# A change to a kernel

A Trainium2 kernel in raw Bass. Each change is traced through the code before it is run; then its result is given, and at the end why.

## The inputs

From the reference program:

~~~python
D_MODEL = 1024
BATCH = 1
SEQ = 1024
DEPTH = 1
HG_HEADS = 8
HG_KEY = 128
HG_VAL = D_MODEL // HG_HEADS
HG_FDIM = HG_HEADS * HG_KEY
HG_VDIM = HG_HEADS * HG_VAL
HG_CHUNK = 64
ATT_GROUPS = ((128, 1), (512, 4), (2048, 16))
N_GROUPS = 3
ATT_HEADS = 8
ATT_HEAD_DIM = 64
ATT_DIM = ATT_HEADS * ATT_HEAD_DIM
ROPE_THETA = 10000.0
N_BRANCH = 2
NORM_EPS = 1e-6
IN_SIZES = (HG_FDIM, HG_FDIM, HG_VDIM, HG_VDIM, 3 * N_GROUPS * ATT_DIM, ATT_DIM, N_BRANCH * D_MODEL)
IN_COLS = HG_FDIM * 2 + HG_VDIM * 2 + 3 * N_GROUPS * ATT_DIM + ATT_DIM + N_BRANCH * D_MODEL
IN_SPLITS = (HG_FDIM, 2 * HG_FDIM, 2 * HG_FDIM + HG_VDIM, 2 * HG_FDIM + 2 * HG_VDIM,
             2 * HG_FDIM + 2 * HG_VDIM + 3 * N_GROUPS * ATT_DIM,
             2 * HG_FDIM + 2 * HG_VDIM + 3 * N_GROUPS * ATT_DIM + ATT_DIM)
kernel_name = "hybrid_hgrn2_dilated_attn_gated_merge"
_drawn_inputs = setup_inputs
def setup_inputs(seed: int = 0) -> dict:
    key = jax.random.key(seed)
    ks = jax.random.split(key, 12)
    x = jax.random.normal(ks[0], (BATCH, SEQ, D_MODEL), jnp.float32)
    offsets = jax.random.randint(ks[1], (BATCH, 1), 0, 4096, dtype=jnp.int32)
    positions = offsets + jnp.arange(SEQ, dtype=jnp.int32)[None, :]
    norm_w = 1.0 + 0.02 * jax.random.normal(ks[2], (DEPTH, D_MODEL), jnp.float32)
    w_in = jax.random.normal(ks[3], (DEPTH, D_MODEL, IN_COLS), jnp.float32) * D_MODEL ** -0.5
    lb_logits = 0.5 * jax.random.normal(ks[4], (DEPTH + 1, HG_FDIM), jnp.float32)
    hgrn_norm_w = 1.0 + 0.02 * jax.random.normal(ks[5], (DEPTH, HG_VAL), jnp.float32)
    w_branch_a = jax.random.normal(ks[6], (DEPTH, HG_VDIM, D_MODEL), jnp.float32) * HG_VDIM ** -0.5
    w_branch_b = jax.random.normal(ks[7], (DEPTH, ATT_DIM, D_MODEL), jnp.float32) * ATT_DIM ** -0.5
    w_out = jax.random.normal(ks[8], (DEPTH, D_MODEL, D_MODEL), jnp.float32) * D_MODEL ** -0.5
    final_norm_w = 1.0 + 0.02 * jax.random.normal(ks[9], (D_MODEL,), jnp.float32)
    return {"x": x, "positions": positions, "norm_w": norm_w, "w_in": w_in, "lb_logits": lb_logits,
            "hgrn_norm_w": hgrn_norm_w, "w_branch_a": w_branch_a, "w_branch_b": w_branch_b,
            "w_out": w_out, "final_norm_w": final_norm_w}
def setup_inputs(seed=0):
    import zlib
    import numpy as np
    out = dict(_drawn_inputs(seed))
    spreads = {}
    factors = {'norm_w': 5.93, 'lb_logits': 3.166, 'hgrn_norm_w': 23.616, 'final_norm_w': 8.113}
    for name, (base, spread) in spreads.items():
        noise = np.random.default_rng([zlib.crc32(name.encode()), seed]).standard_normal(out[name].shape)
        drawn = base * np.exp(spread * noise) if base else spread * noise
        out[name] = __import__('jax').numpy.asarray(drawn.astype(out[name].dtype))
    for name, factor in factors.items():
        out[name] = (out[name] * factor).astype(out[name].dtype)
    return out
~~~

## The kernel

This version passes the check below. Parts that the changes do not touch are left out, as marked.

~~~python
import numpy as np
from contextlib import ExitStack
import concourse.bass as bass
from concourse import mybir
P = 128
D_MODEL = 1024
SEQ = 1024
KT = D_MODEL // P
HEADS = 8
NB = SEQ // P
HALF = SEQ // 2
GROUPS = 3
DILATIONS = (1, 4, 16)
PAIRS = 4
EDIM = 64
HG_CHUNKS = 6
AT_CHUNKS = 10
N_HG = HEADS * HG_CHUNKS
N_AT = PAIRS * AT_CHUNKS
N_IN = N_HG + N_AT
LEVELS = (64, 32, 16, 8, 4, 2)
EPS = 1e-6
NEG = -1e30
ROPE_THETA = 10000.0
TINY = 2.0 ** -64
# ... lines 26 to 40 left out
def shape_constants():
# ... lines 42 to 44 left out
    level[0] = np.tile((s == 2 * c) | (s == 2 * c + 1), (1, 2))
    level[1] = np.tile(s == 2 * c, (1, 2))
    for j, span in enumerate(LEVELS[2:]):
        t = (c // span) * 2 * span + span + c % span
        level[j + 2] = np.tile((t // (2 * span) == s // (2 * span)) & (s % (2 * span) < span), (1, 2))
    i = np.arange(P)[None, :]
    own = np.where(i >= s, 0.0, NEG)
    after = np.where(s >= i, 0.0, NEG)
# ... lines 53 to 59 left out
    col = np.stack([np.tile(inv, 4), sign, np.full(P, EPS), np.full(P, 1.0 / P)], 1).astype(np.float32)
# ... lines 61 to 67 left out
def build(nc, d, out):
    f32, f32r, bf16 = mybir.dt.float32, mybir.dt.float32r, mybir.dt.bfloat16
    u8, i32 = mybir.dt.uint8, mybir.dt.int32
    ACT = mybir.ActivationFunctionType
    ALU = mybir.AluOpType
    AX = mybir.AxisListType
    ctx = ExitStack()
    with ctx:
        sem = lambda name: ctx.enter_context(nc.semaphore(name))
        top = [0]
        def place(name, shape, dt=f32):
            n = int(np.prod(shape[1:])) * {f32: 4, f32r: 4, i32: 4, bf16: 2, u8: 1}[dt]
            t = nc.alloc_sbuf_tensor_at(name, shape, dt, offset=top[0])
            top[0] += (n + 31) // 32 * 32
            assert top[0] <= nc.sbuf_usable_end // 32 * 32, (name, top[0])
            return t
# ... lines 84 to 87 left out
        w_stage = [place(f"w_stage{s}", [P, KT, P]) for s in range(2)]
        w_hi_at = top[0]
        w_hi = [place(f"w_hi{s}", [P, KT, P], f32r) for s in range(2)]
        w_lo = [place(f"w_lo{s}", [P, KT, P], f32r) for s in range(2)]
# ... lines 92 to 189 left out
        z_ps = [ctx.enter_context(nc.psum_tensor(f"z_ps{s}", [P, HALF], f32)) for s in range(2)]
        pa, pb, pc = (ctx.enter_context(nc.psum_tensor(n, [P, 2, HALF], f32)) for n in ("pa", "pb", "pc"))
        gate_d = nc.dram_tensor("gate_d", [2, HEADS, P, SEQ], f32).ap()
        o_a_d = nc.dram_tensor("o_a_d", [HEADS, P, SEQ], f32).ap()
        o_b_d = nc.dram_tensor("o_b_d", [PAIRS, P, SEQ], f32).ap()
        m_d = nc.dram_tensor("m_d", [PAIRS, 2 * GROUPS * NB, P], f32).ap()
# ... lines 196 to 200 left out
        w_loaded = [sem(f"w_loaded{s}") for s in range(2)]
        w_hi_done, w_lo_done = sem("w_hi_done"), sem("w_lo_done")
        z_made = [sem(f"z_made{s}") for s in range(2)]
        z_taken = [sem(f"z_taken{s}") for s in range(2)]
        mask_done = sem("mask_done")
# ... lines 206 to 225 left out
        br_loaded = [sem(f"br_loaded{s}") for s in range(4)]
        br_hi_done, br_lo_done = sem("br_hi_done"), sem("br_lo_done")
        g_loaded = [sem(f"g_loaded{s}") for s in range(2)]
        ya_done, yb_done, mg_sum, mg_hi_done, mg_lo_done = sem("ya_done"), sem("yb_done"), sem("mg_sum"), sem("mg_hi_done"), sem("mg_lo_done")
# ... lines 230 to 233 left out
        oss_done, orms_done, ors2_done, out_done = sem("oss_done"), sem("orms_done"), sem("ors2_done"), sem("out_done")
        out_stored = sem("out_stored")
        block = ctx.enter_context(nc.Block())
        ACT_SQUARES, DVE_SQUARES = (0, 2, 6, 7), (1, 3, 4, 5)
        first = lambda i: isinstance(i, int) and i == 0
        def value(eng, v):
            return v if isinstance(v, int) else eng.to_reg(v)
        UNITS = [(g, h, m) for g in range(GROUPS) for h in range(2) for m in range(4 if g < 2 else 2)]
        N_UNITS = len(UNITS)
        UNIT_SLOTS = {2: (0, 1, 2), 3: (3, 4, 5), 4: (6, 7), 5: (8, 9), 6: (10, 11), 7: (12, 13), 8: (14, 15),
                      9: (16, 17), 10: (18, 19)}
        SUM_AFTER = [1, 3, 5, 7, 9, 11, 13, 15, 16, 17, 18, 19]
        SUM_SLOTS = {3: (0,), 4: (1,), 5: (2,), 6: (3,), 7: (4,), 8: (5,), 9: (6,), 10: (7, 8), 11: (9, 10), 12: (11,)}
        N_SUMS = len(SUM_AFTER)
        ROPE_STEPS = 22
        MASKS = 10
        N_BR = HEADS + PAIRS
        N_UNIT_HG = 2 + len(LEVELS)
        MAX_SLOTS = {8 + u: ((u // 4, u % 4),) for u in range(8)} | {16: ((2, 0), (2, 1))}
        N_MAX = 2 * GROUPS * NB
        max_count = lambda u: 2 * u if u <= 16 else 32 + 4 * (u - 16)
        def out_stage(c):
            return out_stages[c if c < 6 else c - 6][:]
        max_bank = lambda g, m: pc if (g, m) == (2, 1) else pa
        def unit_keys(g, m):
            if g == 0:
                return [(c, 256 * (c - 2 * m), 2 if c < NB - 1 else 1) for c in (2 * m, 2 * m + 1)]
            if g == 1:
                return [(2 * m, 0, 2), (2 * m + 1, 256, 1)]
            return [(4 * m + c, P * c, 1) for c in range(4)]
        def max_queries(g, m):
            if g == 2:
                return [(4 * m + c, P * c, False) for c in range(4)]
            return [(c, 256 * (c % 2), c > 0 if g == 0 else c % 2 == 1) for c in (2 * m, 2 * m + 1)]
        def by_residue(ap, g):
            return ap.rearrange("p (i r) -> p r i", r=DILATIONS[g])
        @block.sync
        def _(sp):
            def load_w(n, s, src):
                sp.dma_start(w_stage[s][:, 0:src.shape[1], :], src).then_inc(w_loaded[s], 16)
            def load_x(t):
                sp.dma_start(x_in[:, t, :], d["x"][P * t:P * (t + 1), :]).then_inc(x_loaded[t], 16)
            sp.dma_start(lb_in[:], d["lb_logits"]).then_inc(lb_loaded, 16)
# ... lines 277 to 293 left out
            def hgrn(i, prev, cur):
                for c in range(HG_CHUNKS):
                    if cur:
                        n = i * HG_CHUNKS + c
                        split = value(sp, n + 1)
                        sp.wait_ge(const_in, 32)
                        sp.wait_ge(w_lo_done, split)
                        sp.dma_start(w_stage[c % 2][:], d["w_in"][bass.ds(n + 2, 1)].rearrange("a p k c -> (a p) k c")).then_inc(w_loaded[c % 2], 16)
                    if prev and c == 1:
                        taken = value(sp, i * HG_CHUNKS)
# ... lines 304 to 318 left out
            with sp.Fori(1, HEADS) as i:
                hgrn(i, True, True)
            def load_stage(n, s):
                if isinstance(n, int) and n >= N_IN:
                    n -= N_IN
                    if n < 16:
                        src = d["w_a"][n // 2] if n % 2 == 0 else d["w_b"][n // 2]
                    else:
                        src = d["w_out"][n - 16]
                    sp.dma_start(w_stage[s][:, 0:src.shape[1], :], src).then_inc(w_loaded[s], 16)
                else:
                    sp.dma_start(w_stage[s][:], d["w_in"][bass.ds(n, 1)].rearrange("a p k c -> (a p) k c")).then_inc(w_loaded[s], 16)
            def attention(i, prev, cur):
                for c in range(AT_CHUNKS):
                    n = N_HG + i * AT_CHUNKS + c
                    if cur:
                        split = value(sp, n + 1)
                        sp.wait_ge(const_in, 32)
                        sp.wait_ge(w_lo_done, split)
                        load_stage(n + 2, c % 2)
                    if first(i) and c == 1:
                        for s in range(2):
                            sp.wait_ge(z_taken[s], N_HG)
                        sp.dma_start(gate_d[1, HEADS - 1], gate[1][:]).then_inc(gate_stored[1], 16)
                        sp.wait_ge(lvl_made, N_UNIT_HG * HEADS)
                    if first(i) and c == 4:
                        sp.wait_ge(oa_done, HEADS)
                        sp.dma_start(o_a_d[HEADS - 1], o_a[:]).then_inc(oa_stored, 16)
                    if cur and c == 9:
                        if first(i):
                            sp.wait_ge(oa_stored, 16 * HEADS)
                            for s in range(2):
                                sp.wait_ge(gate_stored[s], 16 * HEADS)
                        maxed = value(sp, i + 1)
                        sp.wait_ge(const_in, 32)
                        sp.wait_ge(mt_taken, maxed)
                        sp.dma_start(m_d[bass.ds(i, 1)].rearrange("a m q -> (a m) q"), m_t[:]).then_inc(m_stored, 16)
                        stored, normed = value(sp, 16 * i + 16), value(sp, 2 * i)
                        sp.wait_ge(const_in, 32)
                        sp.wait_ge(m_stored, stored)
                        if prev:
                            sp.wait_ge(ob_done, normed)
                        sp.dma_start(m_rows[:], m_d[bass.ds(i, 1)].rearrange("a (h g b) q -> (a h) g (b q)", h=2, g=GROUPS)).then_inc(m_loaded, 16)
                    if cur and 1 <= c <= 6:
                        taken, rotated = value(sp, n), value(sp, i * 6 + c - 1)
                        sp.wait_ge(const_in, 32)
                        for s in range(2):
                            sp.wait_ge(z_taken[s], taken)
                        if c > 1 or not first(i):
                            sp.wait_ge(rope_sum, rotated)
                        for q in range(4):
                            o = q ^ 1
                            sp.dma_start(z_swap[32 * q:32 * q + 32, :], zz[(c - 1) % 2][32 * o:32 * o + 32, :]).then_inc(swapped, 16)
                    if prev and cur and c == 8:
                        done = value(sp, 2 * i)
                        sp.wait_ge(const_in, 32)
                        sp.wait_ge(ob_done, done)
                        sp.dma_start(o_b_d[bass.ds(i - 1, 1)].rearrange("a p t -> (a p) t"), o_b[:]).then_inc(ob_stored, 16)
            attention(0, False, True)
            with sp.Fori(1, PAIRS - 1) as i:
                attention(i, True, True)
            attention(PAIRS - 1, True, True)
            sp.wait_ge(rope_sum, 6 * PAIRS)
            for t in range(N_BR - 1):
                if t >= 4:
                    sp.wait_ge(br_lo_done, t - 3)
                src = o_a_d[t] if t < HEADS else o_b_d[t - HEADS]
                sp.dma_start(br_in[t % 4][:], src).then_inc(br_loaded[t % 4], 16)
            sp.wait_ge(br_lo_done, N_BR - 1)
            for j in range(KT):
                n = N_IN + 2 * j
                for c in range(2):
                    if j:
                        sp.wait_ge(mg_sum, 2 * j)
                    sp.dma_start(g_in[c][:], gate_d[c, j]).then_inc(g_loaded[c], 16)
                    sp.wait_ge(w_lo_done, n + c + 1)
                    load_stage(n + c + 2, c)
            def load_out(c):
                sp.dma_start(out_stage(c), d["w_out"][c]).then_inc(wo_loaded[c - 2], 16)
            def load_y(t):
                sp.dma_start(yy[:, t, :], d["x"][P * t:P * (t + 1), :]).then_inc(y_loaded[t], 16)
            for c in (6, 7):
                sp.wait_ge(w_lo_done, N_IN + 16 + c - 5)
                load_out(c)
            for s in range(2):
                sp.wait_ge(z_made[s], N_IN + 16)
            load_y(0)
            for c in range(2, 6):
                load_out(c)
                if c % 2:
                    load_y(c // 2)
            for t in range(3, NB):
                load_y(t)
            sp.wait_ge(mg_lo_done, 2 * KT)
            sp.dma_start(fnw[:], d["final_norm_w"].to_broadcast([P, D_MODEL])).then_inc(fnw_loaded, 16)
            for t in range(NB):
                sp.wait_ge(out_done, t + 1)
                sp.dma_start(out[P * t:P * (t + 1), :], yy[:, t, :]).then_inc(out_stored, 16)
            sp.wait_ge(out_stored, 16 * NB)
        @block.gpsimd
        def _(pool):
# ... lines 420 to 422 left out
            for n in range(2):
                pool.wait_ge(w_hi_done, n + 1)
                nc.gpsimd.tensor_tensor(w_lo[n][:], w_stage[n][:], w_hi[n][:].bitcast(f32), ALU.subtract).then_inc(w_lo_done, 1)
            steps = [0]
            def link(ins):
                steps[0] += 1
                ins.then_inc(rope_step, 1)
                pool.wait_ge(rope_step, steps[0])
# ... lines 431 to 449 left out
            for s, dst in ((0, sin_t), (1, cos_t)):
                link(nc.gpsimd.tensor_scalar(turns[:], cos_t[:], 1.0 / two_pi, 0.25 * s, ALU.mult, ALU.add))
                link(nc.gpsimd.tensor_scalar(turns[:], turns[:], magic, magic, ALU.add, ALU.subtract))
                for n, part_of_turn in enumerate(parts):
                    link(nc.gpsimd.tensor_scalar(less[:], turns[:], -part_of_turn, None, ALU.mult))
# ... lines 455 to 463 left out
            nc.gpsimd.memset(vb[:], 1.0).then_inc(k_dupped, 1)
            with pool.Fori(0, PAIRS) as i:
                for g in range(2):
                    for h in range(2):
# ... lines 468 to 470 left out
                        pool.wait_ge(k_dupped, copied)
                        own, other = slice(EDIM * h, EDIM * (h + 1)), slice(EDIM * (1 - h), EDIM * (2 - h))
                        nc.gpsimd.tensor_copy(k_dup[g][h][other, :], k_dup[g][h][own, :].bitcast(f32)).then_inc(k_dupped, 1)
        @block.tensor
        def _(pe):
            def x_transpose(u):
                k, hf = u % KT, u // KT
                if u >= 4:
                    pe.wait_ge(h_lo_done, u - 3)
                for t in range(4):
                    last = nc.tensor.transpose((pa, pb)[u // 2 % 2][:, u % 2, P * t:P * (t + 1)],
                                               x_in[:, 4 * hf + t, P * k:P * (k + 1)], ident[:])
                last.then_inc(xt_made, 1)
            pe.wait_ge(const_in, 32)
            for hf in range(2):
                t = slice(HALF * hf, HALF * (hf + 1))
                pe.wait_ge(xn_done, 4 * hf + 4)
                for k in range(4):
                    x_transpose(KT * hf + k)
                pe.wait_ge(w_lo_done, 1)
                for k in range(KT):
                    pe.wait_ge(h_lo_done, KT * hf + k + 1)
# ... lines 493 to 495 left out
                    if k < 4:
                        x_transpose(KT * hf + k + 4)
                last.then_inc(z_made[hf], 1)
            def project(n, s, hf):
                if hf == 0:
                    pe.wait_ge(w_lo_done, n + 1)
                pe.wait_ge(z_taken[hf], n)
                t = slice(HALF * hf, HALF * (hf + 1))
                for k in range(KT):
                    nc.tensor.matmul(z_ps[hf][:], w_hi[s][:, k, :], h_hi[:, k, t], start=k == 0, stop=False)
                    nc.tensor.matmul(z_ps[hf][:], w_hi[s][:, k, :], h_lo[:, k, t], start=False, stop=False)
                    last = nc.tensor.matmul(z_ps[hf][:], w_lo[s][:, k, :], h_hi[:, k, t], start=False, stop=k == KT - 1)
                last.then_inc(z_made[hf], 1)
            def level_product(i, j):
                dst = pb[:, j % 2, :]
# ... lines 511 to 577 left out
            def hgrn(i, prev, cur):
                for slot in range(2 * HG_CHUNKS):
                    if cur:
                        if not first(i) or slot >= 2:
                            project(i * HG_CHUNKS + slot // 2, slot // 2 % 2, slot % 2)
                        hgrn_cur(i, slot)
                    if prev:
                        hgrn_tail(i, slot)
# ... lines 586 to 606 left out
            def scores_t(i, u):
# ... lines 608 to 627 left out
                for blk, at, n in units:
# ... lines 629 to 633 left out
                    nc.tensor.matmul(dst, k_dup[g][h][:, ks], q_st[g][h][:, qs], start=False, stop=False)
                    nc.tensor.matmul(dst, k_lo[g][rows, ks], q_st[g][h][rows, qs], start=False, stop=False)
                    row = shift[:, qs]
                    if g == 1:
# ... lines 638 to 656 left out
            def attention(i, prev, cur):
                for slot in range(2 * AT_CHUNKS):
                    c = slot // 2
                    if cur:
                        project(N_HG + i * AT_CHUNKS + c, c % 2, slot % 2)
                    if first(i):
                        hgrn_tail(HEADS, slot)
                        if slot == 6:
                            pe.wait_ge(on_done, HEADS)
                    if prev:
                        for u in UNIT_SLOTS.get(slot, ()):
                            scores_t(i, u)
                            if u:
                                weighted(i, u - 1)
                        if slot == 11:
                            weighted(i, N_UNITS - 1)
                    if not cur:
                        for hf in range(2):
                            if 3 <= slot < 7:
                                branch(0, 0, hf, (slot - 3,))
                            elif slot == 12:
                                branch(0, 0, hf, (4, 5, 6, 7))
                            elif slot == 13:
                                branch(0, 1, hf, (0, 1, 2))
                    if cur:
                        for g, m in MAX_SLOTS.get(slot, ()):
                            for h in range(2):
                                maxima(i, g, m, h)
                    if cur and slot == 17:
                        maxed, summed = value(pe, i * N_MAX + N_MAX), value(pe, i * N_SUMS)
                        pe.wait_ge(const_in, 32)
                        pe.wait_ge(mx_taken, maxed)
                        if prev:
                            pe.wait_ge(ob_taken, summed)
                        nc.tensor.transpose(pc[0:2 * GROUPS * NB, 0, 0:P], m_all[:], ident[:]).then_inc(mt_made, 1)
                    if cur and slot in (14, 16, 18):
                        g = (slot - 14) // 2
                        for s in range(2):
                            pe.wait_ge(z_taken[s], N_HG + i * AT_CHUNKS + 7 + g)
                        if g:
                            pe.wait_ge(av_taken, i * 6 + 2 * g)
                        for b in range(NB):
                            last = nc.tensor.transpose(pb[:, b // 4, P * (b % 4):P * (b % 4 + 1)], v_t[:, P * b:P * b + P], ident[:])
                        last.then_inc(avt_made, 1)
            def branch(j, b, hf, ks=None):
                n = N_IN + 2 * j + b
                src_hi, src_lo = ((oa_hi, oa_lo), (ob_hi, ob_lo))[b]
                kt = (HEADS, PAIRS)[b]
                t = slice(HALF * hf, HALF * (hf + 1))
                dst = z_ps[hf][:] if b == 0 else pa[:, hf, :]
                for k in ks or range(kt):
                    if j == 0:
                        pe.wait_ge(br_lo_done, HEADS * b + k + 1)
                    if k == 0:
                        pe.wait_ge(w_lo_done, n + 1)
                        pe.wait_ge(z_taken[hf], n - b if j == 0 else n - 1)
                    nc.tensor.matmul(dst, w_hi[b][:, k, :], src_hi[:, k, t], start=k == 0, stop=False)
                    nc.tensor.matmul(dst, w_hi[b][:, k, :], src_lo[:, k, t], start=False, stop=False)
                    last = nc.tensor.matmul(dst, w_lo[b][:, k, :], src_hi[:, k, t], start=False, stop=k == kt - 1)
                if k == kt - 1 and (j, b) != (1, 0):
                    last.then_inc(z_made[hf], 2 if (j, b) == (0, 1) else 1)
            pe.wait_ge(mask_done, MASKS)
            attention(0, False, True)
            with pe.Fori(1, PAIRS - 1) as i:
                attention(i, True, True)
            attention(PAIRS - 1, True, True)
            attention(PAIRS, True, False)
            for hf in range(2):
                branch(1, 0, hf)
            for hf in range(2):
                branch(0, 1, hf, (PAIRS - 1,))
            for j in range(1, KT):
                for b in range(2):
                    for hf in range(2):
                        if (j, b) != (1, 0):
                            branch(j, b, hf)
            def out_product(dst, t, w_h, w_l, cols, ks=range(KT)):
                tt = slice(P * t, P * t + P)
                for k in ks:
                    nc.tensor.matmul(dst, mg_hi[:, k, tt], w_h[:, k, cols], start=k == 0, stop=False)
                    nc.tensor.matmul(dst, mg_hi[:, k, tt], w_l[:, k, cols], start=False, stop=False)
                    last = nc.tensor.matmul(dst, mg_lo[:, k, tt], w_h[:, k, cols], start=False, stop=k == KT - 1)
                return last
            quarter = slice(0, 2 * P)
            pe.wait_ge(w_lo_done, N_IN + 18)
            pe.wait_ge(mg_lo_done, 2 * KT - 2)
            qa_bank = (z_ps[0][:, quarter], z_ps[1][:, quarter], pb[:, 0, quarter], pb[:, 1, quarter])
            for t in range(4):
                if t < 2:
                    pe.wait_ge(z_taken[t], N_IN + 16)
                out_product(qa_bank[t], t, wq_hi, wq_lo, quarter, range(KT - 1))
            pe.wait_ge(mg_lo_done, 2 * KT - 1)
            for t in range(NB):
# ... lines 750 to 753 left out
                out_product(qa_bank[t % 4], t, wq_hi, wq_lo, quarter, range(KT - 1 if t < 4 else 0, KT)).then_inc(qa_made, 1)
            pe.wait_ge(w_lo_done, N_IN + 22)
            pe.wait_ge(ob_taken, N_SUMS * PAIRS)
            for t in range(NB):
                dst = (pc, pa, pb)[t % 3]
                if t == 2:
                    pe.wait_ge(qa_taken, NB)
                if t >= 3:
                    pe.wait_ge(pb_taken, 2 * t - 4)
                out_product(dst[:, 0, :], t, oa_hi, oa_lo, slice(2 * P, 6 * P)).then_inc(pb_made, 1)
                if t == 0:
                    pe.wait_ge(w_lo_done, N_IN + 24)
                out_product(dst[:, 1, 0:2 * P], t, oa_hi, oa_lo, slice(6 * P, 8 * P)).then_inc(pb_made, 1)
        @block.scalar
        def _(act):
# ... lines 769 to 773 left out
            def square(t):
                act.wait_ge(x_loaded[t], 16)
                if t:
                    act.wait_ge(ss_act, ACT_SQUARES.index(t))
                nc.scalar.activation(x_sq[:], x_in[:, t, :], ACT.Square, accum_out=x_ss[:, t:t + 1]).then_inc(ss_act, 1)
            def normalise(hf):
                ts = slice(4 * hf, 4 * hf + 4)
                act.wait_ge(ss_act, 2 * hf + 2)
                act.wait_ge(ss_dve, 2 * hf + 2)
                nc.scalar.activation(x_rms[:, ts], x_ss[:, ts], ACT.Sqrt, scale=1.0 / D_MODEL, bias=col[:, 2:3]).then_inc(rms_done, 1)
                split_hi(hf, hf)
                act.wait_ge(rs_done, hf + 1)
                for t in (4 * hf + 3,):
                    nc.scalar.activation(x_in[:, t, :], x_in[:, t, :], ACT.Copy, scale=x_rs[:, t:t + 1]).then_inc(xn_done, 1)
            def take_x(u):
                k, hf = u % KT, u // KT
                act.wait_ge(xt_made, u + 1)
                nc.scalar.activation(h_hi[:, k, HALF * hf:HALF * (hf + 1)], (pa, pb)[u // 2 % 2][:, u % 2, :], ACT.Copy,
                                     scale=norm_w[:, k:k + 1]).then_inc(h_hi_done, 1)
            def split_hi(n, s):
                if not isinstance(n, int) or n >= 2:
                    act.wait_ge(z_made[1], n - 1)
                act.wait_ge(w_loaded[s], w_count(n, s))
                nc.scalar.activation(w_hi[s][:], w_stage[s][:], ACT.Copy).then_inc(w_hi_done, 1)
            def w_count(n, s):
                return 16 * (n // 2 + 1) if isinstance(n, int) else (n - s) * 8 + 16
            def take(n, hf, dst, func, **kw):
                act.wait_ge(z_made[hf], n + 1)
                nc.scalar.activation(dst[:, HALF * hf:HALF * (hf + 1)], z_ps[hf][:], func, **kw).then_inc(z_taken[hf], 1)
            square(0)
# ... lines 804 to 812 left out
            def level_exp(i, u):
                act.wait_ge(d_done, i * 7 + u + 1)
                nc.scalar.activation(ee[u % 2][:], dd[u % 2][:], ACT.Exp).then_inc(e_done, 1)
            def hgrn_cur(i, slot):
# ... lines 817 to 824 left out
                if slot == 6:
                    act.wait_ge(kt_made, i + 1)
                    for hf in range(2):
                        nc.scalar.activation(k_tok[:, 4 * hf:4 * hf + 4, :], pa[:, hf, :].rearrange("p (c k) -> p c k", k=P), ACT.Copy).then_inc(kt_taken, 1)
                if slot == 8:
                    act.wait_ge(vt_made, i + 1)
                    for hf in range(2):
                        nc.scalar.activation(vv[:, 4 * hf:4 * hf + 4, :], pa[:, hf, :].rearrange("p (c k) -> p c k", k=P), ACT.Copy).then_inc(v_taken, 1)
            def hgrn_tail(i, slot):
                if slot == 2:
# ... lines 835 to 872 left out
            def attention(i, prev, cur):
                for slot in range(2 * AT_CHUNKS):
# ... lines 875 to 891 left out
                    if cur and slot >= 5 and hf == 1 and slot <= 15:
# ... lines 893 to 896 left out
                        if j < 4:
                            for h in range(2):
                                rows = slice(EDIM * h, EDIM * (h + 1))
                                last = nc.scalar.activation((q_st, k_dup)[j % 2][j // 2][h][rows, :], roped[rows, :], ACT.Copy)
                            last.then_inc(qk_hi_done, 1)
                        else:
                            nc.scalar.activation(qk_hi[j % 2][:], qk_full[j % 2][:], ACT.Copy).then_inc(qk_hi_done, 1)
                    if cur and slot in (15, 17, 19):
                        g = (slot - 15) // 2
                        act.wait_ge(avt_made, i * 3 + g + 1)
                        for b in range(2):
                            dst = vb[:, g, 4 * b:4 * b + 4, :].rearrange("p c (x e) -> p c x e", e=EDIM)[:, :, 0:3:2, :]
                            nc.scalar.activation(dst, pb[:, b, :].rearrange("p (c x e) -> p c x e", c=4, x=2), ACT.Copy).then_inc(av_taken, 1)
                    if cur:
                        if c < 6:
                            if not first(i) or c >= 2:
                                act.wait_ge(rope_sum, i * 6 + c - 1)
                            take(n, hf, zz[c % 2], ACT.Copy, scale=0.125 if c % 2 == 0 else 1.0)
                        elif c < 9:
                            g = c - 6
                            act.wait_ge(z_made[hf], n + 1)
                            if hf == 0 and (g or prev):
                                act.wait_ge(avt_made, i * 3 + g)
                            if g == 0 and hf == 0 and prev:
# ... lines 921 to 923 left out
                            dst = v_t[:].rearrange("p (r i) -> p r i", r=r)[:, :, w * hf:w * (hf + 1)]
                            nc.scalar.activation(dst, z_ps[hf][:].rearrange("p (i r) -> p r i", r=r), ACT.Copy).then_inc(z_taken[hf], 1)
                        else:
                            if prev and hf == 0:
# ... lines 928 to 942 left out
                    if not cur:
                        if 1 <= slot < N_BR:
                            branch_hi(slot - 1)
                        if slot in (12, 14):
                            branch_w_hi(N_IN + slot // 2 - 5)
                    if cur and slot == 17:
                        act.wait_ge(mt_made, i + 1)
                        if prev:
                            act.wait_ge(m_stored, 16 * i)
                        nc.scalar.activation(m_t[:], pc[0:2 * GROUPS * NB, 0, 0:P], ACT.Copy, scale=-1.0).then_inc(mt_taken, 1)
            def branch_hi(t):
                if t == 0:
                    act.wait_ge(z_made[1], N_IN)
                if t == HEADS:
                    act.wait_ge(st_made, (PAIRS - 1) * N_UNITS + 16)
                if t == N_BR - 1:
                    act.wait_ge(ob_done, 2 * PAIRS)
                    src = o_b
                else:
                    act.wait_ge(br_loaded[t % 4], 16 * (t // 4 + 1))
                    src = br_in[t % 4]
                dst = oa_hi[:, t, :] if t < HEADS else ob_hi[:, t - HEADS, :]
                nc.scalar.activation(dst, src[:], ACT.Copy).then_inc(br_hi_done, 1)
            def branch_w_hi(n):
                kt = HEADS if n % 2 == 0 else PAIRS
                act.wait_ge(z_made[1], n - 1)
                act.wait_ge(w_loaded[n % 2], w_count(n, n % 2))
                nc.scalar.activation(w_hi[n % 2][:, 0:kt, :], w_stage[n % 2][:, 0:kt, :], ACT.Copy).then_inc(w_hi_done, 1)
            attention(0, False, True)
            with act.Fori(1, PAIRS - 1) as i:
                attention(i, True, True)
            attention(PAIRS - 1, True, True)
            attention(PAIRS, True, False)
            branch_hi(N_BR - 1)
            def split_out_hi(n):
                c = n - N_IN - 16
                if c < 2:
                    act.wait_ge(w_loaded[n % 2], w_count(n, n % 2))
                else:
                    act.wait_ge(wo_loaded[c - 2], 16)
                if c == 2:
                    act.wait_ge(z_made[1], N_IN + 16)
                dst = wq_hi if c < 2 else oa_hi
                nc.scalar.activation(dst[:, :, P * c:P * c + P], out_stage(c), ACT.Copy).then_inc(w_hi_done, 1)
            for j in range(KT):
                for b in range(2):
                    n = N_IN + 2 * j + b + 1
                    if N_IN + 2 < n < N_IN + 16:
                        branch_w_hi(n)
                    elif n >= N_IN + 16:
                        split_out_hi(n)
                if j == KT - 1:
                    split_out_hi(N_IN + 17)
                for hf in range(2):
                    t = slice(HALF * hf, HALF * (hf + 1))
                    act.wait_ge(mg_sum, 2 * j + hf + 1)
                    nc.scalar.activation(mg_hi[:, j, t], part[:, t], ACT.Copy).then_inc(mg_hi_done, 1)
            for c in range(2, 8):
                split_out_hi(N_IN + 16 + c)
            for t in range(NB):
                act.wait_ge(pb_taken, 2 * t + 2)
                nc.scalar.activation(g_in[0][:], yy[:, t, :], ACT.Square, accum_out=o_stat[:, 0, t:t + 1]).then_inc(oss_done, 1)
                act.wait_ge(oss_done, t + 1)
                nc.scalar.activation(o_stat[:, 1, t:t + 1], o_stat[:, 0, t:t + 1], ACT.Sqrt, scale=1.0 / D_MODEL, bias=col[:, 2:3]).then_inc(orms_done, 1)
        @block.vector
        def _(dve):
            dve.wait_ge(lb_loaded, 16)
            nc.vector.tensor_tensor(lb[:, 0, :], lb_in[:, 0, :], lb_in[:, 1, :], ALU.max).then_inc(lb_step, 1)
            dve.wait_ge(lb_step, 1)
            for r in range(2):
                nc.vector.tensor_tensor(lb[:, 1 + r, :], lb_in[:, r, :], lb[:, 0, :], ALU.subtract).then_inc(lb_step, 1)
            dve.wait_ge(const_in, 32)
            def split_lo(n, s):
                dve.wait_ge(w_hi_done, n + 1)
                if isinstance(n, int) and n == 2:
                    dve.wait_ge(w_lo_done, 2)
                nc.vector.tensor_tensor(w_lo[s][:], w_stage[s][:], w_hi[s][:].bitcast(f32), ALU.subtract).then_inc(w_lo_done, 1)
            def square(t):
                dve.wait_ge(x_loaded[t], 16)
                n = DVE_SQUARES.index(t)
                if n:
                    dve.wait_ge(ss_dve, n)
                nc.vector.tensor_tensor_reduce(out=dd[1][:], in0=x_in[:, t, :], in1=x_in[:, t, :], scale=1.0, scalar=0.0,
                                               op0=ALU.mult, op1=ALU.add, accum_out=x_ss[:, t:t + 1]).then_inc(ss_dve, 1)
            square(1)
            square(3)
            for hf in range(2):
                ts = slice(4 * hf, 4 * hf + 4)
                dve.wait_ge(rms_done, hf + 1)
                nc.vector.reciprocal(x_rs[:, ts], x_rms[:, ts]).then_inc(rs_done, 1)
# ... lines 1033 to 1035 left out
                for u in range(KT * hf, KT * hf + KT):
                    k, ts = u % KT, slice(HALF * hf, HALF * (hf + 1))
                    dve.wait_ge(h_hi_done, u + 1)
                    nc.vector.scalar_tensor_tensor(h_lo[:, k, ts], (pa, pb)[u // 2 % 2][:, u % 2, :], norm_w[:, k:k + 1],
                                                   h_hi[:, k, ts].bitcast(f32), ALU.mult, ALU.subtract).then_inc(h_lo_done, 1)
                    if u in (2, 5):
                        square(4 + u // 5)
            dve.wait_ge(hg_loaded, 32)
            dve.wait_ge(init_done, 3)
            def exponents(i, u):
                if u == 0:
                    b = bb[:].rearrange("p (c t) -> p c t", t=P)
                    nc.vector.tensor_tensor(dd[0][:].rearrange("p (c t) -> p c t", t=P), b[:, :, P - 1:P].to_broadcast([P, NB, P]), b, ALU.subtract).then_inc(d_done, 1)
                    return
                span = LEVELS[u - 1]
                n = HALF // span
                b = bb[:].rearrange("p (n two l) -> p n two l", two=2, l=span)
                mid = b[:, :, 0, span - 1:span].to_broadcast([P, n, span])
                dst = dd[u % 2][:].rearrange("p (two n l) -> p two n l", two=2, l=span)
                nc.vector.tensor_tensor(dst[:, 0], b[:, :, 1, :], mid, ALU.subtract)
                nc.vector.tensor_tensor(dst[:, 1], mid, b[:, :, 0, :], ALU.subtract).then_inc(d_done, 1)
            def level_factors(i, u):
                dve.wait_ge(e_done, i * 7 + u + 1)
                if u == 0:
                    nc.vector.tensor_tensor(k_out[:], kk[:], ee[0][:], ALU.mult).then_inc(k_out_done, 1)
                    return
                span = LEVELS[u - 1]
                s = (u - 1) % 2
# ... lines 1064 to 1131 left out
            def hgrn_tail(i, slot):
                if slot == 0:
                    pick(i - 1, N_UNIT_HG - 1)
                if slot == 3:
                    dve.wait_ge(sq_done, 2 * i)
                    nc.vector.tensor_tensor(sq_lo[:], o_sq[:], sq_hi[:].bitcast(f32), ALU.subtract).then_inc(sq_lo_done, 1)
                if slot == 5:
                    dve.wait_ge(ors_done, i)
# ... lines 1140 to 1147 left out
            def lower_bound():
                dve.wait_ge(lb_step, 4)
                nc.vector.tensor_tensor(lb[:, 3, :], lb[:, 1, :], lb[:, 2, :], ALU.add).then_inc(lb_step, 1)
                dve.wait_ge(lb_step, 5)
                nc.vector.reciprocal(lb[:, 3, :], lb[:, 3, :]).then_inc(lb_step, 1)
                dve.wait_ge(lb_step, 6)
                nc.vector.tensor_tensor(lb[:, 4, :], lb[:, 1, :], lb[:, 3, :], ALU.mult).then_inc(lb_step, 1)
                dve.wait_ge(lb_step, 7)
                nc.vector.tensor_scalar(lb[:, 5, :], lb[:, 4, :], -1.0, 1.0, ALU.mult, ALU.add).then_inc(lb_step, 1)
                dve.wait_ge(lb_step, 8)
                nc.vector.tensor_scalar(lb[:, 4, :], lb[:, 4, :], TINY, None, ALU.max).then_inc(lb_step, 1)
                dve.wait_ge(lb_step, 9)
            def hgrn(i, prev, cur):
                for slot in range(2 * HG_CHUNKS):
                    if cur and slot % 2 == 0 and not (first(i) and slot == 0):
                        split_lo(i * HG_CHUNKS + slot // 2 + 1, (slot // 2 + 1) % 2)
                    if first(i) and slot == 0:
                        lower_bound()
                    if prev:
                        hgrn_tail(i, slot)
                    if cur:
                        hgrn_cur(i, slot)
# ... lines 1170 to 1188 left out
            def attention(i, prev, cur):
                for slot in range(2 * AT_CHUNKS):
# ... lines 1191 to 1238 left out
                    if cur and 5 <= slot <= 11 and hf == 1:
# ... lines 1240 to 1242 left out
                        for h in range(2):
                            own, other = slice(EDIM * h, EDIM * (h + 1)), slice(EDIM * (1 - h), EDIM * (2 - h))
                            dst, hi = (q_st[g][h][other, :], q_st[g][h]) if j % 2 == 0 else (k_lo[g][own, :], k_dup[g][h])
                            last = nc.vector.tensor_tensor(dst, roped[own, :], hi[own, :].bitcast(f32), ALU.subtract)
                        last.then_inc(qk_lo_done, 1)
                    if not cur:
                        if 2 <= slot <= N_BR:
                            branch_lo(slot - 2)
                        if slot == 12:
                            branch_w_lo(N_IN + 1)
                        if slot == 13:
                            gated(0, 0)
                            branch_w_lo(N_IN + 2)
                    if prev and slot == (16 if cur else 14):
                        dve.wait_ge(den_done, i)
                        nc.vector.tensor_tensor(r_den[:], r_den[:], s_ag[:], ALU.mult).then_inc(den_ag, 1)
                        dve.wait_ge(den_ag, i)
                        if not isinstance(i, int) or i > 1:
                            dve.wait_ge(ob_stored, 16 * i - 16)
                        for h in range(2):
                            rows = slice(EDIM * h, EDIM * (h + 1))
                            nc.vector.tensor_tensor(o_b[rows, :], acc[h][rows, :], r_den[rows, :], ALU.mult).then_inc(ob_done, 1)
            def branch_lo(t):
                dve.wait_ge(br_hi_done, t + 1)
                lo, hi = (oa_lo[:, t, :], oa_hi[:, t, :]) if t < HEADS else (ob_lo[:, t - HEADS, :], ob_hi[:, t - HEADS, :])
                src = o_b if t == N_BR - 1 else br_in[t % 4]
                nc.vector.tensor_tensor(lo, src[:], hi.bitcast(f32), ALU.subtract).then_inc(br_lo_done, 1)
            def branch_w_lo(n):
                kt, s = HEADS if n % 2 == 0 else PAIRS, n % 2
                dve.wait_ge(w_hi_done, n + 1)
                nc.vector.tensor_tensor(w_lo[s][:, 0:kt, :], w_stage[s][:, 0:kt, :], w_hi[s][:, 0:kt, :].bitcast(f32), ALU.subtract).then_inc(w_lo_done, 1)
            def gated(j, b):
                n = N_IN + 2 * j + b
                dve.wait_ge(g_loaded[b], 16 * (j + 1))
                if b == 0 and j:
                    dve.wait_ge(mg_lo_done, 2 * j)
                for hf in range(2):
                    t = slice(HALF * hf, HALF * (hf + 1))
                    dve.wait_ge(z_made[hf], n + 1)
                    if b == 0:
                        nc.vector.tensor_tensor(part[:, t], z_ps[hf][:], g_in[0][:, t], ALU.mult).then_inc(z_taken[hf], 1)
                    else:
                        nc.vector.tensor_tensor(g_in[1][:, t], pa[:, hf, :], g_in[1][:, t], ALU.mult).then_inc(z_taken[hf], 1)
            attention(0, False, True)
            with dve.Fori(1, PAIRS - 1) as i:
                attention(i, True, True)
            attention(PAIRS - 1, True, True)
            attention(PAIRS, True, False)
            branch_lo(N_BR - 1)
            def split_out_lo(n):
                c = n - N_IN - 16
                dve.wait_ge(w_hi_done, n + 1)
                hi, lo = (wq_hi, wq_lo) if c < 2 else (oa_hi, oa_lo)
                cols = slice(P * c, P * c + P)
                nc.vector.tensor_tensor(lo[:, :, cols], out_stage(c), hi[:, :, cols].bitcast(f32), ALU.subtract).then_inc(w_lo_done, 1)
            for j in range(KT):
                for b in range(2):
                    n = N_IN + 2 * j + b
                    if N_IN + 2 < n + 1 < N_IN + 16:
                        branch_w_lo(n + 1)
                    elif n + 1 >= N_IN + 16:
                        split_out_lo(n + 1)
                        split_out_lo(n + 2)
                    if j or b:
                        gated(j, b)
                for hf in range(2):
                    t = slice(HALF * hf, HALF * (hf + 1))
                    dve.wait_ge(z_taken[hf], N_IN + 2 * j + 2)
                    nc.vector.tensor_tensor(part[:, t], part[:, t], g_in[1][:, t], ALU.add).then_inc(mg_sum, 1)
                for hf in range(2):
                    t = slice(HALF * hf, HALF * (hf + 1))
                    dve.wait_ge(mg_hi_done, 2 * j + hf + 1)
                    nc.vector.tensor_tensor(mg_lo[:, j, t], part[:, t], mg_hi[:, j, t].bitcast(f32), ALU.subtract).then_inc(mg_lo_done, 1)
            for t in range(NB):
                dve.wait_ge(qa_made, t + 1)
                dve.wait_ge(y_loaded[t], 16)
                nc.vector.tensor_tensor(yy[:, t, 0:2 * P], (z_ps[t % 4][:, 0:2 * P] if t % 4 < 2 else pb[:, t % 2, 0:2 * P]), yy[:, t, 0:2 * P], ALU.add).then_inc(qa_taken, 1)
                if t < 6:
                    split_out_lo(N_IN + 18 + t)
            dve.wait_ge(fnw_loaded, 16)
            for t in range(NB + 1):
                if t < NB:
                    src = (pc, pa, pb)[t % 3]
                    dve.wait_ge(pb_made, 2 * t + 1)
                    nc.vector.tensor_tensor(yy[:, t, 2 * P:6 * P], src[:, 0, :], yy[:, t, 2 * P:6 * P], ALU.add).then_inc(pb_taken, 1)
                    dve.wait_ge(pb_made, 2 * t + 2)
                    nc.vector.tensor_tensor(yy[:, t, 6 * P:], src[:, 1, 0:2 * P], yy[:, t, 6 * P:], ALU.add).then_inc(pb_taken, 1)
# ... lines 1330 to 1334 left out
def kernel(**inputs):
# ... lines 1336 to 1353 left out
    d = {k: nc.dram_tensor(k, v.shape, mybir.dt.from_np(v.dtype), kind="ExternalInput").ap() for k, v in arrays.items()}
    out = nc.dram_tensor("out", (SEQ, D_MODEL), mybir.dt.float32, kind="ExternalOutput").ap()
    build(nc, d, out)
    r = run_bass_kernel_spmd(nc, [arrays], core_ids=[0])
    return r.results[0]["out"].reshape(1, SEQ, D_MODEL)
~~~

## The check

Each version is built for the chip and then run in the instruction-level simulator with its race detector on. The run must end, and the outputs must be finite and agree with the reference within bounds. A version can fail by a data race, a semaphore race, a deadlock, NaN or inf, wrong values, a read of memory that it has not written, or a refusal by the build. The simulator fills memory that was never written with NaN and refuses most reads of bytes that still belong to an earlier tile.

## Change 1, to the kernel above

~~~diff
--- before.py
+++ after.py
@@ -252,6 +252,8 @@
         MAX_SLOTS = {8 + u: ((u // 4, u % 4),) for u in range(8)} | {16: ((2, 0), (2, 1))}
         N_MAX = 2 * GROUPS * NB
         max_count = lambda u: 2 * u if u <= 16 else 32 + 4 * (u - 16)
+        def branch_tiles(n):
+            return slice(0, HEADS) if n % 2 == 0 else slice(PAIRS * (n // 2 % 2), PAIRS * (n // 2 % 2 + 1))
         def out_stage(c):
             return out_stages[c if c < 6 else c - 6][:]
         max_bank = lambda g, m: pc if (g, m) == (2, 1) else pa
@@ -384,15 +386,16 @@
                     sp.wait_ge(br_lo_done, t - 3)
                 src = o_a_d[t] if t < HEADS else o_b_d[t - HEADS]
                 sp.dma_start(br_in[t % 4][:], src).then_inc(br_loaded[t % 4], 16)
-            sp.wait_ge(br_lo_done, N_BR - 1)
             for j in range(KT):
                 n = N_IN + 2 * j
                 for c in range(2):
+                    sp.wait_ge(w_lo_done, n + c + 1)
+                    load_stage(n + c + 2, c)
+                    if j == c == 0:
+                        sp.wait_ge(br_lo_done, N_BR - 1)
                     if j:
                         sp.wait_ge(mg_sum, 2 * j)
                     sp.dma_start(g_in[c][:], gate_d[c, j]).then_inc(g_loaded[c], 16)
-                    sp.wait_ge(w_lo_done, n + c + 1)
-                    load_stage(n + c + 2, c)
             def load_out(c):
                 sp.dma_start(out_stage(c), d["w_out"][c]).then_inc(wo_loaded[c - 2], 16)
             def load_y(t):
@@ -710,9 +713,10 @@
                     if k == 0:
                         pe.wait_ge(w_lo_done, n + 1)
                         pe.wait_ge(z_taken[hf], n - b if j == 0 else n - 1)
-                    nc.tensor.matmul(dst, w_hi[b][:, k, :], src_hi[:, k, t], start=k == 0, stop=False)
-                    nc.tensor.matmul(dst, w_hi[b][:, k, :], src_lo[:, k, t], start=False, stop=False)
-                    last = nc.tensor.matmul(dst, w_lo[b][:, k, :], src_hi[:, k, t], start=False, stop=k == kt - 1)
+                    wk = branch_tiles(n).start + k
+                    nc.tensor.matmul(dst, w_hi[b][:, wk, :], src_hi[:, k, t], start=k == 0, stop=False)
+                    nc.tensor.matmul(dst, w_hi[b][:, wk, :], src_lo[:, k, t], start=False, stop=False)
+                    last = nc.tensor.matmul(dst, w_lo[b][:, wk, :], src_hi[:, k, t], start=False, stop=k == kt - 1)
                 if k == kt - 1 and (j, b) != (1, 0):
                     last.then_inc(z_made[hf], 2 if (j, b) == (0, 1) else 1)
             pe.wait_ge(mask_done, MASKS)
@@ -965,15 +969,16 @@
                 nc.scalar.activation(dst, src[:], ACT.Copy).then_inc(br_hi_done, 1)
             def branch_w_hi(n):
                 kt = HEADS if n % 2 == 0 else PAIRS
-                act.wait_ge(z_made[1], n - 1)
+                act.wait_ge(z_made[1], n - 1 if n % 2 == 0 or n < N_IN + 2 else n - 3)
                 act.wait_ge(w_loaded[n % 2], w_count(n, n % 2))
-                nc.scalar.activation(w_hi[n % 2][:, 0:kt, :], w_stage[n % 2][:, 0:kt, :], ACT.Copy).then_inc(w_hi_done, 1)
+                nc.scalar.activation(w_hi[n % 2][:, branch_tiles(n), :], w_stage[n % 2][:, 0:kt, :], ACT.Copy).then_inc(w_hi_done, 1)
             attention(0, False, True)
             with act.Fori(1, PAIRS - 1) as i:
                 attention(i, True, True)
             attention(PAIRS - 1, True, True)
             attention(PAIRS, True, False)
             branch_hi(N_BR - 1)
+            branch_w_hi(N_IN + 3)
             def split_out_hi(n):
                 c = n - N_IN - 16
                 if c < 2:
@@ -987,7 +992,9 @@
             for j in range(KT):
                 for b in range(2):
                     n = N_IN + 2 * j + b + 1
-                    if N_IN + 2 < n < N_IN + 16:
+                    if (j, b) == (0, 0):
+                        branch_w_hi(N_IN + 4)
+                    elif N_IN + 4 < n < N_IN + 16:
                         branch_w_hi(n)
                     elif n >= N_IN + 16:
                         split_out_hi(n)
@@ -1270,7 +1277,8 @@
             def branch_w_lo(n):
                 kt, s = HEADS if n % 2 == 0 else PAIRS, n % 2
                 dve.wait_ge(w_hi_done, n + 1)
-                nc.vector.tensor_tensor(w_lo[s][:, 0:kt, :], w_stage[s][:, 0:kt, :], w_hi[s][:, 0:kt, :].bitcast(f32), ALU.subtract).then_inc(w_lo_done, 1)
+                ks = branch_tiles(n)
+                nc.vector.tensor_tensor(w_lo[s][:, ks, :], w_stage[s][:, 0:kt, :], w_hi[s][:, ks, :].bitcast(f32), ALU.subtract).then_inc(w_lo_done, 1)
             def gated(j, b):
                 n = N_IN + 2 * j + b
                 dve.wait_ge(g_loaded[b], 16 * (j + 1))
@@ -1289,6 +1297,7 @@
             attention(PAIRS - 1, True, True)
             attention(PAIRS, True, False)
             branch_lo(N_BR - 1)
+            branch_w_lo(N_IN + 3)
             def split_out_lo(n):
                 c = n - N_IN - 16
                 dve.wait_ge(w_hi_done, n + 1)
@@ -1298,13 +1307,15 @@
             for j in range(KT):
                 for b in range(2):
                     n = N_IN + 2 * j + b
-                    if N_IN + 2 < n + 1 < N_IN + 16:
+                    if N_IN + 4 < n + 1 < N_IN + 16:
                         branch_w_lo(n + 1)
                     elif n + 1 >= N_IN + 16:
                         split_out_lo(n + 1)
                         split_out_lo(n + 2)
                     if j or b:
                         gated(j, b)
+                    if (j, b) == (0, 1):
+                        branch_w_lo(N_IN + 4)
                 for hf in range(2):
                     t = slice(HALF * hf, HALF * (hf + 1))
                     dve.wait_ge(z_taken[hf], N_IN + 2 * j + 2)
~~~

### Trace

1. The hunks in order.
 - `branch_tiles(n)`: new; even n gives tiles 0:8, odd n gives 0:4 or 4:8 by `n // 2 % 2`.
 - SP merge loop: each `load_stage` and its `w_lo_done` wait move ahead of the `mg_sum` wait and the `g_in` load; the `br_lo_done` wait moves inside j = c = 0, after the first load.
 - PE `branch`: weight tile index becomes `wk = branch_tiles(n).start + k`.
 - ACT `branch_w_hi`: odd n from N_IN+3 up waits on z_made[1] at n-3 instead of n-1, and writes `branch_tiles(n)`.
 - ACT: `branch_w_hi(N_IN + 3)` before the j loop, `branch_w_hi(N_IN + 4)` at (0,0), later ones unchanged.
 - DVE `branch_w_lo`: same tiles in w_hi and w_lo.
 - DVE: `branch_w_lo(N_IN + 3)` before the loop; `branch_w_lo(N_IN + 4)` after `gated(0, 1)`; the loop starts above N_IN+4.

2. Numbers: N_HG = 48, N_AT = 40, so N_IN = 88. Odd n: 89//2 = 44 gives tiles 0:4; 91//2 = 45 gives 4:8; 93 gives 0:4; 95 gives 4:8; 103//2 = 51 gives 4:8. `w_hi[1]` and `w_lo[1]` have KT = 8 tiles, so every slice is in bounds. The staged source stays `w_stage[1][:, 0:4, :]`, four tiles against a four-tile destination. PE, ACT and DVE use the same function with the same n, so what is written is what is read. No operand changes memory or dtype.

3. SP first load. Does `load_stage(90, 0)` overwrite w_stage[0] too soon, with the `br_lo_done` wait gone from in front? It waits on `w_lo_done` ≥ 89, so DVE has finished the low half of n = 88, which itself waited on `w_hi_done` ≥ 89. Both readers of w_stage[0] are done. The br_in loads already run beside stages 88 and 89 in the old code and their order is unchanged. g_in[0] still follows `br_lo_done` ≥ 11, so whatever that wait protects for g_in keeps it; g_in[1] comes later on the same queue and is also issued after it.

4. Can SP now hold up anything it used to release? j = 0, c = 0: w_lo_done ≥ 89, load 90, br_lo_done ≥ 11, g_in[0]. DVE runs branch_lo(0..10) in slots 2 to 12, before `gated(0, 0)` in slot 13, so eleven arrive without g_in. Then c = 1: w_lo_done ≥ 90, supplied by `branch_w_lo(N_IN + 1)` in slot 12; load 91, g_in[1]. j = 1: w_lo_done ≥ 91 comes from `branch_w_lo(N_IN + 2)` in slot 13; load 92 leaves before the mg_sum ≥ 2 wait. That order matters in step 7.

5. z_made[1] and the earlier wait. The projections leave it at 88. Branch (0,0) makes 89. Branch (1,0) adds nothing; branch (0,1) with k = 3 comes after it and adds 2, making 91. Branch (1,1) makes 92, (2,0) 93, (2,1) 94.
 n = 91 waits for 88. Who last read w_hi[1] tiles 4:8? Projection 87, slot 1, whose hf = 1 completion is count 88. Branch (0,1) reads only tiles 0:4, so ACT writing 4:8 beside it touches other bytes.
 n = 93 waits for 90, and overwrites the tiles of 89. The count moves from 89 to 91 with branch (0,1), so 90 cannot be met before it.
 n = 95 waits for 92, which is branch (1,1), the reader of 91's tiles. n = 103 waits for 100; branch (5,1), n = 99, brings the count to 100 and its tiles (99//2 = 49) are 4:8. The Trainium skill states that MATMULs start and complete in program order, so the hf = 1 count also covers hf = 0.
 Even n: 92 still waits for 91, reached by an instruction issued after branch (1,0), the reader of 90. Closed.

6. w_lo[1] has no direct wait on PE. `branch_w_lo(n)` waits on `w_hi_done` ≥ n + 1, raised by the ACT instruction that passed the z_made wait, so the order carries over. The ACT sequence is 89 (slot 12), 90 (slot 14), 91 after branch_hi(11), 92 at (0,0), then nothing until j = 2, b = 0 with n = 93. DVE: 89, 90, 91, 92, then at j = 2, b = 0, n + 1 = 93. Each n appears once on each engine and in rising order, so the counts still name their stages.

7. Deadlock round the moved splits.
 ACT 91: waits load 91, issued by SP in step 4; w_count(91,1) = 16·46 is the 46th load of slot 1. DVE then gives w_lo_done = 92.
 PE after attention: branch (1,0) needs w_lo_done ≥ 91 and z_taken ≥ 89 (from gated(0,0)); then branch (0,1) k = 3 needs br_lo_done ≥ 12, from branch_lo(11), which DVE runs before 91. z_made goes to 91.
 ACT 92 at (0,0): z_made[1] ≥ 91 and load 92. SP issued load 92 before its mg_sum wait, so it is not behind mg_sum.
 DVE j = 0, b = 1: gated(0,1) needs z_made ≥ 90 and g_loaded[1] ≥ 16, both supplied; branch_w_lo(92) needs w_hi_done ≥ 93, which ACT gives; then mg_sum reaches 2. ACT waits for mg_sum only after 92. No cycle.

8. Middle trips. j = 1: DVE makes no split; gated(1,0) needs g_loaded[0] ≥ 32, issued after mg_sum ≥ 2. gated(1,1) needs z_made ≥ 92 and g_loaded[1] ≥ 32; SP reaches the latter after w_lo_done ≥ 92, already there, and load 93. PE branch (1,1) has w_lo_done ≥ 92 and z_taken ≥ 90.
 j = 2: ACT 93 (z_made ≥ 90, load 93 present), then 94 (z_made[1] ≥ 93 from branch (2,0), which needs w_lo_done ≥ 93 and z_taken ≥ 91 from gated(1,0)). DVE: 93, gated(2,0), 94, gated(2,1). SP: load 94 at w_lo_done ≥ 93, mg_sum ≥ 4, g_in[0], load 95 at w_lo_done ≥ 94, g_in[1]. Each wait is on work earlier in some queue.

9. Last trip, j = 7. SP: w_lo_done ≥ 103, load 104, mg_sum ≥ 14, g_in[0]; w_lo_done ≥ 104, load 105, g_in[1]. DVE: 103, gated(7,0), split_out_lo(104), (105), gated(7,1). ACT: 103 (z_made ≥ 100), 104, 105. Load 105 needs only 103's low split and g_in[0] issued. wq_hi is still written after ACT's `mg_sum` ≥ 14 wait of j = 6, as before. Each w_stage slot has one load in flight, since the next waits for the previous split, so no semaphore count mixes two DMAs.

10. Could g_in be overwritten early? Every j ≥ 1 keeps `mg_sum` ≥ 2j just before the DMA, and mg_sum follows the gated reads and the add on DVE. Later `load_out(2..5)` still waits z_made ≥ 104 on both halves, after every branch.

11. Left-out placement lines (between w_lo and z_ps) include uses of `w_hi_at`; whether something else lives in the upper half of w_hi[1] or w_lo[1] during the merge is not shown. The printed reuse that could touch it, out_stages, waits for z_made ≥ 104, later than the last weight read.

12. Weighing: no fault found. The riskiest new access is ACT's write of w_hi[1] tiles 4:8 for n = 91 while branch (0,1) still reads w_hi[1]; `act.wait_ge(z_made[1], ... n - 3)` at 88 and the disjoint tiles close it. The remaining doubt is the unseen aliasing. The forecast is a pass.

Verdict before the run: it passes the check (chance of passing: 88 in 100).

### Result

The version passed the check.

## Why change 1 passed

A near version deadlocked:

~~~text
DeadlockException: Deadlock detected!
simulate(): machine quiescent with 15 timeline(s) still parked — deadlock:
  Core 0: SP waits for DVE, DVE waits for ACT, ACT waits for SP.
  The program has branches, so an instruction said to be still to come may never run.
  Core 0: SP is stuck at I-684 (DMACopy, kernel.py:395): mg_sum (Sem201) is 0 and must be >= 2.
~~~

From that version to this one:

~~~diff
--- before.py
+++ after.py
@@ -387,13 +387,14 @@
                 src = o_a_d[t] if t < HEADS else o_b_d[t - HEADS]
                 sp.dma_start(br_in[t % 4][:], src).then_inc(br_loaded[t % 4], 16)
-            sp.wait_ge(br_lo_done, N_BR - 1)
             for j in range(KT):
                 n = N_IN + 2 * j
                 for c in range(2):
+                    sp.wait_ge(w_lo_done, n + c + 1)
+                    load_stage(n + c + 2, c)
+                    if j == c == 0:
+                        sp.wait_ge(br_lo_done, N_BR - 1)
                     if j:
                         sp.wait_ge(mg_sum, 2 * j)
                     sp.dma_start(g_in[c][:], gate_d[c, j]).then_inc(g_loaded[c], 16)
-                    sp.wait_ge(w_lo_done, n + c + 1)
-                    load_stage(n + c + 2, c)
             def load_out(c):
                 sp.dma_start(out_stage(c), d["w_out"][c]).then_inc(wo_loaded[c - 2], 16)
~~~

The change makes DVE run `branch_w_lo(N_IN + 4)`, stage 92, right after `gated(0, 1)`, ahead of the j = 0 adds that raise `mg_sum` to 2. That split needs ACT's high half (`w_hi_done` ≥ 93), and ACT needs load 92 in `w_stage[0]`. So load 92 must leave SP before SP waits for `mg_sum` ≥ 2.

Here it does: at j = 1, c = 0 `load_stage(n + c + 2, c)` with n = 90 is issued after `w_lo_done` ≥ 91 and before `sp.wait_ge(mg_sum, 2 * j)`.

The near version puts the `mg_sum` wait and the `g_in` load first. Its message shows the resulting cycle: SP waits for DVE, DVE for ACT, ACT for SP, with SP's DMA stuck where "mg_sum (Sem201) is 0 and must be >= 2". The stage number 92 is read from the code; the message does not print it.

The kernel before the change also had the load after the wait. It was safe because DVE split 91 and 92 only in the j = 1 trip, after the j = 0 adds. The rule, from the code, is that each queue issues in order, so a load behind a wait cannot feed the work that satisfies that wait.

The early write for stage 91 is kept apart by the disjoint tiles 4:8 against 0:4 and by `z_made[1]` ≥ 88.

The trace in hindsight. The forecast was right. Step 7 decided it: "SP issued load 92 before its mg_sum wait, so it is not behind mg_sum", on the order found in step 4. That is the very cycle in the near version's message.

Step 11 is too broad where it says "The printed reuse that could touch it, out_stages, waits for z_made ≥ 104". `load_out(6)` and `load_out(7)` run before that wait and wait for `w_lo_done` ≥ 105 and ≥ 106; only loads 2 to 5 follow it. Those two go to `out_stages[0]` and `out_stages[1]`, which `split_out_hi` also reads for stages 104 and 105, loaded into `w_stage`, so they do not touch w_hi or w_lo.

Step 11 also rested on left-out placement lines. The simulated run settles its aliasing doubt as far as the checker sees; the run on a chip is not run.

To carry over. When a weight split is moved ahead of the adds that raise a semaphore, check that the DMA feeding that split is issued ahead of the loading queue's wait for the count that those adds raise.
